# A change to a kernel

A Trainium2 kernel in raw Bass. Each change is traced through the code before it is run; then its result is given, and at the end why.

## The inputs

From the reference program:

~~~python
D_MODEL = 1024
BATCH = 1
SEQ = 512
DEPTH = 2
HEAD_DIM = 64
A_HEADS = 8
A_KV_HEADS = 2
B_HEADS = 8
B_KV_HEADS = 2
IDX_HEADS = 8
IDX_DIM = 64
WINDOW = 128
BLOCK = 128
TOPK_MAX = 256
ROPE_THETA = 10000.0
D_FF = ((-(-8 * D_MODEL // 3)) + 255) // 256 * 256
ALPHA = (2.0 * DEPTH) ** 0.25
BETA = (8.0 * DEPTH) ** -0.25
A_Q = A_HEADS * HEAD_DIM
A_KV = A_KV_HEADS * HEAD_DIM
B_Q = B_HEADS * HEAD_DIM
B_KV = B_KV_HEADS * HEAD_DIM
I_Q = IDX_HEADS * IDX_DIM
I_K = IDX_DIM
I_W = IDX_HEADS
_PIECES = [A_Q, A_KV, A_KV, B_Q, B_KV, B_KV, I_Q, I_K]
SPLITS = [int(v) for v in np.cumsum(_PIECES)]
D_IN = SPLITS[-1] + I_W
kernel_name = "hybrid_swa_sink_dsa_deepnorm_adaln"
_drawn_inputs = setup_inputs
def setup_inputs(seed: int = 0) -> dict:
    key = jax.random.key(seed)
    ks = jax.random.split(key, 20)
    f32 = jnp.float32
    nrm = lambda k, shape, s: jax.random.normal(k, shape, f32) * s
    x = nrm(ks[0], (BATCH, SEQ, D_MODEL), 1.0)
    c = nrm(ks[1], (BATCH, D_MODEL), 1.0)
    offset = jax.random.randint(ks[2], (BATCH, 1), 0, 1024, dtype=jnp.int32)
    positions = offset + jnp.arange(SEQ, dtype=jnp.int32)[None, :]
    w_ada = nrm(ks[3], (DEPTH, D_MODEL, 6 * D_MODEL), 0.5 * D_MODEL ** -0.5)
    b_ada = nrm(ks[4], (DEPTH, 6 * D_MODEL), 0.01)
    col_scale = np.ones((D_IN,), np.float32)
    col_scale[SPLITS[1]:SPLITS[2]] = BETA
    col_scale[SPLITS[4]:SPLITS[5]] = BETA
    w_in = nrm(ks[5], (DEPTH, D_MODEL, D_IN), D_MODEL ** -0.5) * jnp.asarray(col_scale)
    attn_sinks = nrm(ks[6], (DEPTH, A_HEADS), 1.0)
    g_a = 1.0 + nrm(ks[7], (DEPTH, A_Q), 0.02)
    g_b = 1.0 + nrm(ks[8], (DEPTH, B_Q), 0.02)
    w_o = nrm(ks[9], (DEPTH, A_Q + B_Q, D_MODEL), BETA * (A_Q + B_Q) ** -0.5)
    ln1_g = 1.0 + nrm(ks[10], (DEPTH, D_MODEL), 0.02)
    ln1_b = nrm(ks[11], (DEPTH, D_MODEL), 0.02)
    w_gate = nrm(ks[12], (DEPTH, D_MODEL, D_FF), D_MODEL ** -0.5)
    w_up = nrm(ks[13], (DEPTH, D_MODEL, D_FF), D_MODEL ** -0.5)
    w_down = nrm(ks[14], (DEPTH, D_FF, D_MODEL), BETA * D_FF ** -0.5)
    ln2_g = 1.0 + nrm(ks[15], (DEPTH, D_MODEL), 0.02)
    ln2_b = nrm(ks[16], (DEPTH, D_MODEL), 0.02)
    return {"x": x, "c": c, "positions": positions, "w_ada": w_ada, "b_ada": b_ada,
            "w_in": w_in, "attn_sinks": attn_sinks, "g_a": g_a, "g_b": g_b, "w_o": w_o,
            "ln1_g": ln1_g, "ln1_b": ln1_b, "w_gate": w_gate, "w_up": w_up, "w_down": w_down,
            "ln2_g": ln2_g, "ln2_b": ln2_b}
def setup_inputs(seed=0):
    import zlib
    import numpy as np
    out = dict(_drawn_inputs(seed))
    spreads = {}
    factors = {'attn_sinks': 4.013, 'g_a': 6.032, 'g_b': 5.72}
    for name, (base, spread) in spreads.items():
        noise = np.random.default_rng([zlib.crc32(name.encode()), seed]).standard_normal(out[name].shape)
        drawn = base * np.exp(spread * noise) if base else spread * noise
        out[name] = __import__('jax').numpy.asarray(drawn.astype(out[name].dtype))
    for name, factor in factors.items():
        out[name] = (out[name] * factor).astype(out[name].dtype)
    return out
~~~

## The kernel

This version passes the check below. Parts that the changes do not touch are left out, as marked.

~~~python
from collections import namedtuple
from contextlib import ExitStack
import numpy as np
import concourse.bass as bass
from concourse import mybir
F32 = mybir.dt.float32
F32R = mybir.dt.float32r
I32 = mybir.dt.int32
ALU = mybir.AluOpType
ACT = mybir.ActivationFunctionType
P = 128
D_MODEL, SEQ, DEPTH = 1024, 512, 2
HD = 64
HEADS = 8
KV_HEADS = 2
PAIRS = HEADS // KV_HEADS
TOPK = min(256, SEQ // 4)
D_FF = ((-(-8 * D_MODEL // 3)) + 255) // 256 * 256
ALPHA = (2.0 * DEPTH) ** 0.25
LN_EPS, RMS_EPS = 1e-5, 1e-6
ROPE_THETA = 10000.0
T = SEQ // P
KD = D_MODEL // P
HALF = D_MODEL // 2
FC = D_FF // P
FG = (12, FC - 12)
PW = 1024
CW = (512, 328, 512, 256, 512)
CK = (2, 2, 2, 4, 2)
CP = tuple(KD // k for k in CK)
C0P = tuple(sum(CP[:c]) for c in range(5))
WO_P = sum(CP)
GU_P = (WO_P + 8, WO_P + 8 + 2 * FG[0] + FG[0])
DN_P = (GU_P[0] + 2 * FG[0], GU_P[1] + 2 * FG[1])
NP = DN_P[1] + FG[1]
RING = 4
assert NP % RING == 0 and NP == 92 and D_MODEL == 1024 and SEQ == 512
PHASES = [(C0P[c], CP[c]) for c in range(5)] + [(WO_P, 4), (WO_P + 4, 4)]
for _g in range(2):
    PHASES += [(DN_P[_g], FG[_g] // 2), (DN_P[_g] + FG[_g] // 2, FG[_g] // 2)]
WO0, WO1, DN00, DN01, DN10, DN11 = range(5, 11)
BANKS = {0: 0, 1: 4, 2: 0, 3: 0, WO0: 0, WO1: 4, DN00: 0, DN01: 4, DN10: 4, DN11: 0}
GU_BANK = (4, 0)
Run = namedtuple("Run", "l g f0 n")
RUNS = (Run(0, 1, 0, FG[1]), Run(1, 0, 4, FG[0] - 4), Run(1, 1, 0, FG[1]))
UNIT_ROWS = HALF
COLS = SEQ // 2
A_BANK, C_BANK, E_BANK, GU_TEMP = (0, 1), (5, 2), (4, 3), (6, 7)
T3_BANKS = (2, 3)
def own_units(n):
    units = [("G1", 0), ("X", 0)]
    for f in range(n):
        units += [("S4", f - 1)] if f > 0 else []
        units += [("X", f + 1)] if f + 1 < n else []
# ... lines 55 to 61 stand in the diff
SC_W = 1152
P_RING = 4
QB_BANK = 5
QB_FREE = 40
REDUCE_AT = 36
PAIRS_FROM = 48
PT_RING = 4
DVE_HEADS = (3, 7)
LAG_T, LAG_V = 3, 5
LAG_NORM, LAG_ROOT, LAG_SCALE, LAG_Y, LAG_SPLIT = 6, 7, 8, 11, 12
QB_FRONT = 3
QB_STEPS = (None,) * QB_FRONT + (1,) + tuple(4 + 5 * n // 2 for n in range((T - 1) * CP[4]))
ROPE_AT = tuple(QB_STEPS[CP[4] * t + CP[4] - 1] + 2 for t in range(T))
QB_AT = (9, 21, 30, 45)
ASIDE = range(2 * KD + 4, 3 * KD)
WO_AT = (42, 47, 52, 57)
GATE_AT = 63
GAIN_AT = (39, 44, 49, 54, 58, 60, 62, 64)
AFFINE_AT = (4, 8, 18, 28)
EARLY_ROUNDS = 2
INDEX_ROUNDS = 3
ROUNDS_AT = {1: [5 * n // 2 for n in range(TOPK // 8 - EARLY_ROUNDS)],
             2: [8, 12, 16, 19, 24, 26, 29] + [39, 41, 43, 46, 48, 50, 52],
             3: [1 + 13 * n // 4 for n in range(TOPK // 8 - EARLY_ROUNDS - INDEX_ROUNDS)]}
ROUND_TILES = {i: [t for t in IDX_TILES if i in ROUNDS_AT[t]] for i in range(64)}
MASKS_AT = {36: (1,), 41: (3,), 54: (2,)}
SH1, SC1, SH2, SC2, GT1, GT2 = range(6)
ADA_ORDER = ((0, SH1), (0, SC1), (0, SH2), (0, GT1), (0, SC2), (1, SH1), (1, SC1), (1, SH2), (1, SC2),
             (0, GT2), (1, GT1), (1, GT2))
ADA_COLUMNS = 8
SUM_FIRST = ((1, 3, 5, 7), (8, 9, 10))
VECTOR_FIRST = ((0, 2, 4, 6), (11, 12, 13, 14, 15))
MOD_WIDE = (P, 64)
TAKEN = -3.3e38
CUT = -3.1e38
NEG = -1.0e38
def keys_of(unit):
    kind, t = unit
    lo = max(t - 1, 0) * P if kind == "A" else 0
    return lo, (t + 1) * P
def build_trunk(nc, x, x_t, c_col, positions, inv_freq, weights, w_ada, b_ada, b_gate, ln_col, ln_row, sinks, g_col, out):
    with ExitStack() as ctx:
        def sb(name, shape, dt=F32, on=ctx):
            return on.enter_context(nc.sbuf_tensor(name, shape, dt))
        def sem(name):
            return ctx.enter_context(nc.semaphore(name))
        bank = [ctx.enter_context(nc.psum_tensor(f"bank{i}", [P, 512], F32)) for i in range(8)]
        w_raw = sb("w_raw", [P, RING, PW])
        w_hi = sb("w_hi", [P, RING, PW], F32R)
        w_lo = sb("w_lo", [P, RING, PW], F32R)
        xs = sb("xs", [P, T, D_MODEL])
        with ExitStack() as behind:
            hT_hi_raw = sb("hT_hi_raw", [P, KD, SEQ], on=behind)
            hT_lo_raw = sb("hT_lo_raw", [P, KD, SEQ], on=behind)
            t4_lo = sb("t4_lo", [P, KD // 2, COLS], F32R, on=behind)
            sb("ada_slots", [P, RING - 2, PW], on=behind)
            t1_lo_slot = sb("t1_lo_slot", [P, KD // 2, COLS], F32R, on=behind)
            t4_hi = sb("t4_hi", [P, KD // 2, COLS], F32R, on=behind)
            t1_hi_acc = sb("t1_hi_acc", [P, KD // 2, COLS], F32R, on=behind)
            t2_hi = sb("t2_hi", [P, KD // 2, COLS], F32R, on=behind)
            sb("gate_row", [P, PW], on=behind)
            t1_hi_row = sb("t1_hi_row", [P, KD // 2, COLS], F32R, on=behind)
            t1_lo_row = sb("t1_lo_row", [P, KD // 2, COLS], F32R, on=behind)
        hT_hi = sb("hT_hi", [P, KD, SEQ], F32R)
        hT_lo = sb("hT_lo", [P, KD, SEQ], F32R)
        scratch = sb("scratch", [P, PW])
        ada_w = sb("ada_w", [P, RING, PW])
        ada_acc = sb("ada_acc", [P, 2, PW])
        gt_row = sb("gt_row", [P, D_MODEL])
        g_row = sb("g_row", [P, D_MODEL])
        b_row = sb("b_row", [P, D_MODEL])
        ident = sb("ident", [P, P])
        ones = sb("ones", [P, P])
        band = sb("band", [P, 2 * P])
        cos_t = sb("cos_t", [P, T, HD])
        sin_t = sb("sin_t", [P, T, HD])
        cc = sb("cc", [P, 2, KD])
        modb = sb("modb", [P, 6 * DEPTH, KD])
        mod = sb("mod", [P, 6 * DEPTH, KD])
        mod_sum = sb("mod_sum", [P, KD])
# ... lines 142 to 254 left out
        sink_diff = sem("sink_diff")
        sink_exp = sem("sink_exp")
# ... lines 257 to 282 left out
        mod_summed = sem("mod_summed")
        mod_reduced = sem("mod_reduced")
        gate_in = [sem("gate_in0"), sem("gate_in1")]
        gt_spread = sem("gt_spread")
        gt_taken = sem("gt_taken")
        dve_step = sem("dve_step")
        rope_angle = sem("rope_angle")
        rope_table = sem("rope_table")
        t_raw = sem("t_raw")
        t_step = sem("t_step")
        t_hi_ready = sem("t_hi_ready")
        t_lo_ready = sem("t_lo_ready")
        weights_summed = sem("weights_summed")
        unit_hi = sem("unit_hi")
        unit_lo = sem("unit_lo")
        p1_done = sem("p1_done")
        p2_done = sem("p2_done")
        p3_done = sem("p3_done")
        p4_done = sem("p4_done")
        p5_done = sem("p5_done")
        p6_done = sem("p6_done")
        p7_done = sem("p7_done")
        c_seeded = sem("c_seeded")
        p16_taken = sem("p16_taken")
        p167_taken = sem("p167_taken")
        x_summed = sem("x_summed")
        gate2_summed = sem("gate2_summed")
        up2_summed = sem("up2_summed")
        silu1_done = sem("silu1_done")
        gu1_ready = sem("gu1_ready")
        def mod_column(g, k, n):
            b, at = (2 + k // 4, (k % 4) * P) if g == 0 else (6, k * 64)
            return bank[b][:, at:at + n]
        def ring_place(n):
            return n if n < ASIDE[0] else n - len(ASIDE)
        def ring_lap(n):
            return (ring_place(n) - 2 * KD) // RING + 1
        def columns_to(g):
            return sum(v not in (GT1, GT2) for _, v in ADA_ORDER[:g + 1])
        def acc_of(g):
            return g % 2 if g < 5 else int(g not in (9, 11))
        def converted(l, p):
            return l * NP + p + 1
        def used(l, p):
            return RING + l * NP + p + 1
        def gained(p):
            l, j = p // NP, (p % NP - WO_P) % 4
            return [(slice(kk * 512, (kk + 1) * 512), gcol[:, l, j // 2, (2 * j + kk) % 4:(2 * j + kk) % 4 + 1])
                    for kk in range(2)]
        def slot(l, p):
            return (l * NP + p) % RING
        def place(q, t):
            return WO0_ORDER.index(t) if q == WO0 else t
        def wait_phase(eng, l, q, t):
            if place(q, t) < T - 1:
                eng.wait_ge(tile_done, l * 33 + 3 * q + place(q, t) + 1)
            else:
                eng.wait_ge(piece_used, used(l, PHASES[q][0] + PHASES[q][1] - 1))
        def dve_chunks(stage, t):
            return 0 if stage > 0 and t < 2 else 4
        def scaled_dve(stage, t):
            return t + 1 if stage == 0 else T + 2 * (stage - 1) + max(t - 1, 0)
        def x_columns(stage, t, b0, k):
            if stage == 0:
                return xs[:, t, k * P:(k + 1) * P]
            return bank[b0 + 2 * (t % 2) + k // 4][:, (k % 4) * P:(k % 4 + 1) * P]
        def h_part(stage, t):
            return gt_row if stage == 0 and t % 2 else scratch
        def parts_free(eng, stage, t):
            back = 2 if stage == 0 else 1
            if stage > 0 or t >= back:
                eng.wait_ge(h_hi, at_tile(stage, t) - back)
                eng.wait_ge(h_lo, at_tile(stage, t) - back)
        def at_tile(stage, t):
            return T * stage + t + 1
        def at_chunk(l, c, t):
            return 20 * l + 4 * c + t + 1
        def at_evac(l, c, t):
            return at_chunk(l, c, t) - T
        def at_roped(l, c, t):
            return (12 * l if c % 2 == 0 else 8 * l) + 4 * (c // 2) + t + 1
        def at_head(l, u, h):
            return 64 * l + 8 * u + h + 1
        def at_unit(l, u):
            return 8 * l + u + 1
        def at_z(l, q, t):
            return 24 * l + 4 * (q - WO0) + t + 1
        def rs_index(l, r):
            return 16 * l + r
        def qk_bank(c, t):
            return {0: 4 + t, 2: (4, 6, 7, 4)[t], 4: 2}[c]
        def index_bank(h):
            return bank[4 + (h + 2) % 4]
        def run_of(l, g):
            return next((r for r in RUNS if (r.l, r.g) == (l, g)), None)
        def earlier(r):
            return RUNS[:RUNS.index(r)]
        def at_f(r, f):
            return sum(e.n for e in earlier(r)) + f + 1
        def at_p3(r, f):
            return sum(e.n - 1 for e in earlier(r)) + f + 1
        def at_own(r, kind, f):
            return sum(len(own_units(e.n)) for e in earlier(r)) + own_units(r.n).index((kind, f)) + 1
        def at_sum(r, kind, f):
            return sum(2 * e.n for e in earlier(r)) + 2 * f + SUMS.index(kind) + 1
        def gate_piece(r, f):
            return GU_P[r.g] + 2 * (r.f0 + f)
        def up_piece(r, f):
            return gate_piece(r, f) + 1
        def done_before(r):
            return gu_before(r.l, r.g) + r.f0
        def place7(r, kind, f):
            last = f == r.n - 1
            at = {"G1": (0, (f + 1) % 2), "U2": (3, 1) if last else (0, (f + 1) % 2), "S2": (1, 0), "G2": (1, 1),
                  "S3": (2, 0), "S1": (2, 1), "S4": (1, 0) if last else (3, 0)}[kind]
            return (at[0] + slot(r.l, gate_piece(r, 0))) % RING, at[1]
        def unit_in(w, r, kind, f):
            s, half = place7(r, kind, f)
            return w[:, s, half * HALF:(half + 1) * HALF]
        def both_in(w, r, kind, f):
            return w[:, place7(r, kind, f)[0], :]
        def y_views(r, f, w):
            halves = w_raw[:].rearrange("p s (two n) -> p (s two) n", two=2)
            g1, u2 = 2 * slot(r.l, gate_piece(r, f)), 2 * slot(r.l, up_piece(r, f - 1)) + 1
            first = "G1" if g1 < u2 else "U2"
            src = halves[:, min(g1, u2):max(g1, u2) + 1:abs(u2 - g1), :]
            assert place7(r, first, f if first == "G1" else f - 1)[1] == 0
            return src, both_in(w, r, "G1", f).rearrange("p (two n) -> p two n", two=2)
        def raw_ready(eng, l, p):
            eng.wait_ge(raw_in[slot(l, p)], 16 * ((l * NP + p) // RING + 1))
        def gu_before(l, g):
            return l * FC + g * FG[0]
        def s_bank(n):
            return bank[3 + n % 2] if n < QB_FREE else bank[(QB_BANK, 3, 4)[(n - QB_FREE) % 3]]
        def on_dve(u, h):
            return u >= 6 and h in DVE_HEADS
        dve_heads = 2 * len(DVE_HEADS)
        def wait_pT(eng, l, u, h):
            flat = [(a, b) for a in range(8) for b in range(HEADS) if (a, b) <= (u, h)]
            n_dve = sum(on_dve(a, b) for a, b in flat)
            if on_dve(u, h):
                eng.wait_ge(pT_dve, l * dve_heads + n_dve)
            else:
                eng.wait_ge(pT_act, l * (64 - dve_heads) + len(flat) - n_dve)
        def back(u, h, n):
            i = 8 * u + h - n
            return None if i < 0 else (i // 8, i % 8)
        def rope_views(c, t):
            heads = (8, 4, 8, 2, 8)[c]
            v = pk[:, t, 0:heads * HD] if c in (1, 3) else pq[:, (c // 2) % 2, t, :]
            parts = scratch if c % 2 == 0 else gt_row
            return heads, [a.rearrange("p (h d) -> p h d", h=heads)
                           for a in (v, parts[:, 0:heads * HD], parts[:, 512:512 + heads * HD])]
        def rotate(engine, c, t, src=None):
            heads, (v, a, b) = rope_views(c, t)
            if src is not None:
                v = src[:].rearrange("p (h d) -> p h d", h=heads)
            def over_heads(table):
                return table[:, t, :].unsqueeze(1).to_broadcast([P, heads, HD])
            halves = [x.rearrange("p h (two n) -> p h two n", two=2) for x in (v, b, over_heads(sin_t))]
            engine.tensor_tensor(halves[1], halves[0][:, :, ::-1, :], halves[2], ALU.mult)
            return engine.tensor_tensor(a, v, over_heads(cos_t), ALU.mult)
        def rotate_sum(engine, c, t):
            _, (v, a, b) = rope_views(c, t)
            return engine.tensor_tensor(v, a, b, ALU.add)
        block = ctx.enter_context(nc.Block())
        @block.sync
        def _(sp):
# ... lines 451 to 475 left out
        def _(pool):
# ... lines 477 to 658 left out
        def _(pe):
# ... lines 660 to 912 left out
            def pair_scores(l, u, h):
                t = UNITS[u][1]
# ... lines 915 to 922 left out
            def head_scores(l, u, h):
                kind, t = UNITS[u]
                lo, hi = keys_of(UNITS[u])
# ... lines 926 to 935 left out
                if kind == "B" and h == 0:
# ... lines 937 to 939 left out
                a = int(kind == "A")
                pe.matmul(s_bank(n)[:, 0:hi - lo], qT[:, a, h // 2, t * P:(t + 1) * P],
                          kT[:, a, h % 2, lo:hi], start=True, stop=True).then_inc(scored, 1)
            def transpose_p(l, u, h):
                lo, hi = keys_of(UNITS[u])
# ... lines 945 to 952 left out
            def head_values(l, u, h):
                kind, t = UNITS[u]
                lo, hi = keys_of(UNITS[u])
# ... lines 956 to 961 left out
                v = v_a if kind == "A" else v_b
# ... lines 963 to 992 left out
            def out_first(l, t):
                p0, n = PHASES[WO0]
                pe.wait_ge(yT_lo, at_unit(l, UNITS.index(("B", t))))
# ... lines 996 to 1318 left out
        def _(act):
# ... lines 1320 to 1332 left out
                act.wait_ge(x_transposed, at_tile(stage, t))
                if stage == 0:
                    act.wait_ge(x_in[t], 16)
                parts_free(act, stage, t)
                if t == 0 and stage % 2 == 1:
                    act.wait_ge(yT_lo, at_unit(stage // 2, 7))
                    act.wait_ge(gt_taken, 2 * (stage // 2) + 1)
                elif t == 0 and stage > 0:
                    act.wait_ge(gt_taken, stage)
                for k in range(dve_chunks(stage, t), KD):
                    m = nc.scalar.activation(h_part(stage, t)[:, k * P:(k + 1) * P],
                                             x_columns(stage, t, b0, k), ACT.Identity, scale=hcoef[:, stage, 0, k:k + 1],
                                             bias=hcoef[:, stage, 1, k:k + 1])
                m.then_inc(h_scaled_act, 1)
                convert(stage // 2, upto)
                act.wait_ge(h_scaled_act, at_tile(stage, t))
                act.wait_ge(h_scaled_dve, scaled_dve(stage, t))
                nc.scalar.activation(hT_hi[:, :, t * P:(t + 1) * P],
                                     h_part(stage, t)[:].rearrange("p (k s) -> p k s", k=KD), ACT.Copy)\
                    .then_inc(h_hi, 1)
            def evacuate(l, c, t):
                wait_phase(act, l, c, t)
                src = bank[QB_BANK if c == 4 else BANKS[c] + t]
                if c in (0, 2, 4):
                    if l == 0 and c == 2:
                        act.wait_ge(aside_summed, 3)
                    if l > 0 and c == 0:
                        act.wait_ge(qk_transposed, at_chunk(l - 1, 4, t))
                    elif l > 0 and c == 2:
                        act.wait_ge(p_transposed, 64 * l)
                    nc.scalar.activation(pq[:, (c // 2) % 2, t, :], src[:], ACT.Copy).then_inc(proj_evac, 1)
                elif c == 1:
                    if l > 0:
                        act.wait_ge(qk_transposed, at_chunk(l - 1, 3, t))
                    for d in range(2):
                        nc.scalar.activation(pk[:, t, d * HD:(d + 1) * HD], src[:, 0:HD], ACT.Copy)
                    nc.scalar.activation(pk[:, t, P:2 * P], src[:, HD:HD + P], ACT.Copy)
                    nc.scalar.activation(v_b[:, t, 0:P], src[:, HD + P:HD + 2 * P], ACT.Copy)
                    nc.scalar.activation(v_b[:, t, P:P + HD], src[:, HD + P:2 * HD + P], ACT.Copy)
                    nc.scalar.activation(wi[:, t, :], src[:, HD + 2 * P:HD + 2 * P + HEADS], ACT.Copy,
                                         scale=HEADS ** -0.5 * HD ** -0.5).then_inc(proj_evac, 1)
                else:
                    act.wait_ge(qk_transposed, at_chunk(l, 1, t))
                    nc.scalar.activation(pk[:, t, 0:P], src[:, 0:P], ACT.Copy)
                    nc.scalar.activation(v_a[:, t, 0:P], src[:, P:2 * P], ACT.Copy)
                    nc.scalar.activation(v_a[:, t, P:P + HD], src[:, P:P + HD], ACT.Copy).then_inc(proj_evac, 1)
            def scale_aside(i):
                act.wait_ge(aside_in[i], 16)
                nc.scalar.activation(aside[i], aside[i], ACT.Copy, scale=cc[:, 1, 4 + i:5 + i]).then_inc(aside_scaled, 1)
            def copy_q(l, c, t):
                act.wait_ge(qk_transposed, at_chunk(l, c, t))
                if c == 4 and t == 0:
                    act.wait_ge(idx_scored, 24 * (l + 1))
                nc.scalar.activation(qT[:, (c // 2) % 2, :, t * P:(t + 1) * P],
                                     bank[qk_bank(c, t)][:].rearrange("p (j s) -> p j s", j=4), ACT.Copy)\
                    .then_inc(qk_ready, 1)
            def copy_keys(l, c):
                act.wait_ge(qk_transposed, at_chunk(l, c, T - 1))
                if c == 1:
                    nc.scalar.activation(kiT[:], bank[4][:], ACT.Copy).then_inc(qk_ready, 1)
                for g in range(KV_HEADS):
                    half = slice(g * HD, (g + 1) * HD)
                    nc.scalar.activation(kT[half, c // 2, g, :], bank[5 if c == 1 else 0][half, :], ACT.Copy)\
                        .then_inc(qk_ready, 1 if (c, g) == (1, 0) else 2)
            def relu(l, i, h):
                act.wait_ge(idx_scored, 24 * l + 8 * i + h + 1)
                part = index_bank(h)[:, 0:(IDX_TILES[i] + 1) * P]
                nc.scalar.activation(part, part, ACT.Relu).then_inc(relu_done, 1)
            def exponential(l, u, h):
                lo, hi = keys_of(UNITS[u])
                n = 8 * u + h
                act.wait_ge(masked, at_head(l, u, h))
                p = prob[:, n % P_RING, 0:hi - lo]
                nc.scalar.activation(p, p, ACT.Exp, scale=-1.0, bias=nmax[:, u % 2, h:h + 1],
                                     accum_out=rowsum[:, u % 2, h:h + 1]).then_inc(probs, 1)
            def copy_p(l, u, h):
                lo, hi = keys_of(UNITS[u])
                act.wait_ge(p_transposed, at_head(l, u, h))
                if before := back(u, h, PT_RING):
                    act.wait_ge(av_done, at_head(l, *before))
                nc.scalar.activation(pT[:, h % PT_RING, 0:hi - lo], bank[6 + h % 2][:, 0:hi - lo], ACT.Copy)\
                    .then_inc(pT_act, 1)
            def sink_weight(l, u):
                act.wait_ge(sink_diff, 4 * l + u + 1)
                nc.scalar.activation(es[:, u % 2, :], es[:, u % 2, :], ACT.Exp).then_inc(sink_exp, 1)
            def square_y(l, u):
                act.wait_ge(y_normed, at_unit(l, u))
                nc.scalar.activation(bank[u % 2][:], y[:, u % 2, :], ACT.Square, scale=512 ** -0.5,
                                     accum_out=mean_sq[:, u % 2, :]).then_inc(y_squared, 1)
            def scale_y(l, u):
                n = rs_index(l, u)
                act.wait_ge(rs_done, n + 1)
                act.wait_ge(y_squared, at_unit(l, u))
                nc.scalar.activation(y[:, u % 2, :], y[:, u % 2, :], ACT.Copy, scale=rs_out[:, n:n + 1])\
                    .then_inc(y_ready, 1)
            def split_y(l, u):
                kind, t = UNITS[u]
                act.wait_ge(y_transposed, at_unit(l, u))
                k0 = 0 if kind == "A" else 4
                nc.scalar.activation(hT_hi[:, k0:k0 + 4, t * P:(t + 1) * P],
                                     bank[2][:].rearrange("p (k s) -> p k s", k=4), ACT.Copy).then_inc(yT_hi, 1)
            def attention(l):
                for i in range(64 + LAG_SPLIT):
                    if 0 <= i - LAG_T < 64:
                        u, h = (i - LAG_T) // 8, (i - LAG_T) % 8
                        if not on_dve(u, h):
                            copy_p(l, u, h)
                    if i < 64:
                        exponential(l, i // 8, i % 8)
                        u, h = i // 8, i % 8
                        if h == 7 and UNITS[u][0] == "A":
                            sink_weight(l, u)
                    if i - 1 in QB_STEPS[CP[4] - 1::CP[4]]:
                        evacuate(l, 4, QB_STEPS.index(i - 1) // CP[4])
                    for lag, part in ((LAG_NORM, square_y), (LAG_SCALE, scale_y), (LAG_SPLIT, split_y)):
                        if (i - lag) % 8 == 7 and i > lag:
                            part(l, (i - lag) // 8)
                    if i in QB_AT:
                        copy_q(l, 4, QB_AT.index(i))
                    if i in WO_AT:
                        convert(l, WO_P + WO_AT.index(i) + 1)
            def feed(l, g):
                p0 = GU_P[g]
                f0 = gu_before(l, g)
                s0 = slot(l, p0)
                with act.Fori(0, FG[g] // 2) as i:
                    for f in range(2):
                        act.wait_ge(piece_used, i * 4 + used(l, p0 + 2 * f))
                        nc.scalar.activation(silu_g[:, f, :], bank[GU_BANK[g] + 2 * f][:], ACT.Silu)\
                            .then_inc(gate_read, 1)
                        for j in (2 * f + 4, 2 * f + 5):
                            s = (s0 + j) % RING
                            act.wait_ge(raw_in[s], i * 16 + 16 * ((l * NP + p0 + j) // RING + 1))
                            act.wait_ge(piece_used, i * 4 + (l * NP + p0 + j + 1))
                            nc.scalar.activation(w_hi[:, s, :], w_raw[:, s, :], ACT.Copy).then_inc(hi_ready, 1)
                        act.wait_ge(gu_ready, i * 2 + (f0 + f + 1 + 2))
                        nc.scalar.activation(gu_hi[:, bass.ds(i * 2 + f, 1), :], gu[:, f:f + 1, :], ACT.Copy)\
                            .then_inc(gu_hi_ready, 1)
                conv[0] += 4 * (FG[g] // 2)
            def split_input(l, n):
                act.wait_ge(t_raw, 4 * l + T_ORDER.index(n) + 1)
                if n == 3 and l > 0:
                    act.wait_ge(piece_used, used(l, gate_piece(run_of(l, 0), 0) - 1))
                    for half in range(2):
                        m = nc.scalar.activation(t3_part(hT_hi, half), t3_raw(half), ACT.Copy)
                    m.then_inc(t_hi_ready, 1)
                    return
                if n == 0 and l > 0:
                    act.wait_ge(gt_spread, 2 * l + 2)
                hi, raw = ((t1_hi[l][:], t1_b[l]), (t2_hi[:], t2_b), (t4_hi[:], t4_b),
                           (hT_hi[(slice(None),) + b12], hT_lo_raw[(slice(None),) + b12]))[n]
                nc.scalar.activation(hi, raw, ACT.Copy).then_inc(t_hi_ready, 1)
            def feed_seven(r):
                def entry(f, s):
                    if f == 0:
                        act.wait_ge(piece_used, used(r.l, gate_piece(r, 0) - RING + s))
                def first_unit():
                    raw_ready(act, r.l, gate_piece(r, 0))
                    entry(0, 0)
                    nc.scalar.activation(unit_in(w_hi, r, "G1", 0), w_raw[:, slot(r.l, gate_piece(r, 0)), 0:HALF], ACT.Copy)\
                        .then_inc(unit_hi, 1)
                def y_unit(f):
                    raw_ready(act, r.l, up_piece(r, f - 1))
                    raw_ready(act, r.l, gate_piece(r, f))
                    act.wait_ge(p1_done, at_f(r, f - 1))
                    if f >= 2:
                        act.wait_ge(p4_done, at_f(r, f - 2))
# ... lines 1500 to 1716 left out
        def _(dve):
# ... lines 1718 to 1831 left out
                    dve.wait_ge(h_lo, at_tile(0, T - 1))
                else:
                    dve.wait_ge(roped, at_roped(0, 0, t) - 1)
                rotate(nc.vector, 0, t, bank[BANKS[0] + t]).then_inc(rotated, 1)
                dve.wait_ge(rotated, at_roped(0, 0, t))
                rotate_sum(nc.vector, 0, t).then_inc(roped, 1)
            def add_index_head(l, i, h):
                t = IDX_TILES[i]
                w = (t + 1) * P
                n = 24 * l + 8 * i + h
                dve.wait_ge(relu_done, n + 1)
                part = index_bank(h)[:, 0:w]
                sc = scores[:, SC_AT[t]:SC_AT[t] + w]
                weight = wi[:, t, h:h + 1]
                if h == 0:
                    nc.vector.tensor_scalar(sc, part, weight, None, ALU.mult).then_inc(idx_acc, 1)
                else:
                    nc.vector.scalar_tensor_tensor(out=sc, in0=part, scalar=weight, in1=sc, op0=ALU.mult, op1=ALU.add)\
                        .then_inc(idx_acc, 1)
                dve.wait_ge(idx_acc, n + 1)
                if h == HEADS - 1:
                    own = scores[:, SC_AT[t] + t * P:SC_AT[t] + w]
                    step(nc.vector.tensor_tensor(own, own, band[:, P:2 * P], ALU.add))
                    top_step[t] = steps[0]
            def top_max(t):
                sc = scores[:, SC_AT[t]:SC_AT[t] + (t + 1) * P]
                dve.wait_ge(dve_step, top_step[t])
                nc.vector.max(top8[:, t, :], sc).then_inc(dve_step, 1)
                steps[0] += 1
                top_step[t] = steps[0]
            def top_replace(t):
                sc = scores[:, SC_AT[t]:SC_AT[t] + (t + 1) * P]
                dve.wait_ge(dve_step, top_step[t])
                nc.vector.match_replace(out=sc, in_to_replace=top8[:, t, :], in_values=sc, imm_value=TAKEN)\
                    .then_inc(dve_step, 1)
                steps[0] += 1
                top_step[t] = steps[0]
            def top_rounds(r0, r1):
                for r in range(r0, r1):
                    for t in IDX_TILES:
                        top_max(t)
                    for t in IDX_TILES:
                        top_replace(t)
            def top_mask(t):
                sc = scores[:, SC_AT[t]:SC_AT[t] + (t + 1) * P]
                dve.wait_ge(dve_step, top_step[t])
                step(nc.vector.tensor_scalar(sc, sc, CUT, NEG, ALU.is_gt, ALU.mult))
            def mask_scores(l, u, h):
                kind, t = UNITS[u]
                lo, hi = keys_of(UNITS[u])
                n = 8 * u + h
                dve.wait_ge(scored, at_head(l, u, h))
                if n >= P_RING:
                    dve.wait_ge(p_transposed, at_head(l, u, h) - P_RING)
                else:
                    dve.wait_ge(qk_transposed, at_chunk(l, 2, T - 1))
                if h == 0 and u >= 2:
                    dve.wait_ge(probs, at_head(l, u - 2, 7))
                if kind == "A":
                    mask = band[:] if t > 0 else band[:, P:2 * P]
                    start = nsink[:, l, h:h + 1]
                else:
                    mask = scores[:, SC_AT[t]:SC_AT[t] + hi - lo] if t > 0 else band[:, P:2 * P]
                    start = 3.0e38
                nc.vector.tensor_tensor_reduce(out=prob[:, n % P_RING, 0:hi - lo], in0=s_bank(n)[:, 0:hi - lo],
                                               in1=mask, scale=-(HD ** -0.5), scalar=start, op0=ALU.add,
                                               op1=ALU.min, accum_out=nmax[:, u % 2, h:h + 1]).then_inc(masked, 1)
            def copy_p(l, u, h):
                lo, hi = keys_of(UNITS[u])
                dve.wait_ge(p_transposed, at_head(l, u, h))
                if before := back(u, h, PT_RING):
                    dve.wait_ge(av_done, at_head(l, *before))
                nc.vector.tensor_copy(pT[:, h % PT_RING, 0:hi - lo], bank[6 + h % 2][:, 0:hi - lo]).then_inc(pT_dve, 1)
            def sink_difference(l, u):
                dve.wait_ge(masked, at_head(l, u, 7))
                nc.vector.tensor_tensor(es[:, u % 2, :], nmax[:, u % 2, :], nsink[:, l, :], ALU.subtract)\
                    .then_inc(sink_diff, 1)
            def norm_y(l, u):
                kind, t = UNITS[u]
                b = u % 2
                dve.wait_ge(probs, at_head(l, u, 7))
                total = rowsum[:, b, :]
                if kind == "A":
                    dve.wait_ge(sink_exp, 4 * l + u + 1)
                    step(nc.vector.tensor_tensor(es[:, b, :], rowsum[:, b, :], es[:, b, :], ALU.add))
                    total = es[:, b, :]
                step(nc.vector.reciprocal(recip[:, b, :], total))
                dve.wait_ge(av_done, at_head(l, u, 7))
                if u >= 2:
                    dve.wait_ge(y_transposed, at_unit(l, u - 2))
                nc.vector.tensor_tensor(y[:, b, :].rearrange("p (h d) -> p h d", h=HEADS),
                                        bank[b][:].rearrange("p (h d) -> p h d", h=HEADS),
                                        recip[:, b, :].unsqueeze(2).to_broadcast([P, HEADS, HD]), ALU.mult)\
                    .then_inc(y_normed, 1)
            def ask_root(l, u):
                n = rs_index(l, u)
                dve.wait_ge(y_squared, at_unit(l, u))
                nc.vector.tensor_scalar(rs_in[:, n:n + 1], mean_sq[:, u % 2, :], RMS_EPS, None, ALU.add)\
                    .then_inc(rs_asked, 1)
            def split_y(l, u):
                kind, t = UNITS[u]
                k0 = 0 if kind == "A" else 4
                dve.wait_ge(yT_hi, at_unit(l, u))
                cols = slice(t * P, (t + 1) * P)
                nc.vector.tensor_tensor(hT_lo[:, k0:k0 + 4, cols], bank[2][:].rearrange("p (k s) -> p k s", k=4),
                                        hT_hi[:, k0:k0 + 4, cols].bitcast(F32), ALU.subtract).then_inc(yT_lo, 1)
            def residual(l, q, t, first):
                half = (q - WO0) % 2
                cols = slice(half * HALF, (half + 1) * HALF)
                wait_phase(dve, l, q, t)
                if q == WO0 and l > 0:
                    dve.wait_ge(affine_done, at_tile(2 * l - 1, t))
                elif q == WO0:
                    dve.wait_ge(x_rows_in[t], 16)
                nc.vector.tensor_tensor(ztmp[:], bank[BANKS[q] + t][:], gt_row[:, cols], ALU.mult)\
                    .then_inc(z_done, 1)
                dve.wait_ge(z_done, at_z(l, q, place(q, t)))
                step(nc.vector.scalar_tensor_tensor(out=xs[:, t, cols], in0=xs[:, t, cols],
                                                    scalar=ALPHA if first else 1.0, in1=ztmp[:],
                                                    op0=ALU.mult, op1=ALU.add))
                if q in (WO0, WO1, DN10, DN11):
                    steps[0] += 1
                    nc.vector.bn_stats(stats[:, t, half, :], xs[:, t, cols]).then_inc(dve_step, 1)
            def moments(l, second, t):
                r = rs_index(l, 8 + 4 * second + t)
                dve.wait_ge(dve_step, steps[0])
                step(nc.vector.bn_aggr(mean_var[:, t, :], stats[:, t, :, :]))
                nc.vector.tensor_scalar(rs_in[:, r:r + 1], mean_var[:, t, 1:2], LN_EPS, None, ALU.add)\
                    .then_inc(rs_asked, 1)
            def normalise(l, second, t):
                r = rs_index(l, 8 + 4 * second + t)
                dve.wait_ge(rs_done, r + 1)
                nc.vector.tensor_scalar(xs[:, t, :], xs[:, t, :], mean_var[:, t, 0:1], rs_out[:, r:r + 1],
                                        ALU.subtract, ALU.mult).then_inc(xhat_ready, 1)
            def output_tile(t):
                r = rs_index(DEPTH - 1, 12 + t)
                dve.wait_ge(row_in, 32 * 2 * DEPTH)
                for half in range(2):
                    cols = slice(half * HALF, (half + 1) * HALF)
                    m = nc.vector.scalar_tensor_tensor(out=xs[:, t, cols], in0=xs[:, t, cols],
                                                       scalar=mean_var[:, t, 0:1], in1=g_row[:, cols],
                                                       op0=ALU.subtract, op1=ALU.mult)
                    if t == T - 1 and half == 0:
                        dve.wait_ge(last_root, 1)
                        nc.vector.reciprocal(rs_out[:, r:r + 1], rs_out[:, r:r + 1]).then_inc(rs_done, 1)
                step(m)
                dve.wait_ge(rs_done, r + 1)
                for half in range(2):
                    cols = slice(half * HALF, (half + 1) * HALF)
                    nc.vector.scalar_tensor_tensor(out=xs[:, t, cols], in0=xs[:, t, cols],
                                                   scalar=rs_out[:, r:r + 1], in1=b_row[:, cols],
                                                   op0=ALU.mult, op1=ALU.add).then_inc(out_ready, 1)
            def last_tiles(l, q, b0):
                second = int(q == DN11)
                stage = 2 * l + 1 + second
                pieces = (l, GU_P[0]) if q == WO1 else (l + 1, 0)
                def convert_next(n):
                    convert(pieces[0], pieces[1] + n)
                for t in range(T):
                    residual(l, q, t, not second)
                    moments(l, second, t)
                    if t == T - 1:
                        convert_next(2)
                    normalise(l, second, t)
                    if 0 < t < T - 1:
                        split_h(stage, t - 1)
                    if t == T - 2:
# ... lines 1999 to 2054 left out
            def attention(l):
                for i in range(64 + LAG_SPLIT):
# ... lines 2057 to 2060 left out
                    if i < 64:
                        u, h = i // 8, i % 8
                        mask_scores(l, u, h)
                        if h == 7 and UNITS[u][0] == "A":
# ... lines 2065 to 2501 left out
    before = np.concatenate([np.stack([one, zero])[None], rows[:-1]])
# ... lines 2503 to 2527 left out
~~~

## The check

Each version is built for the chip and then run in the instruction-level simulator with its race detector on. The run must end, and the outputs must be finite and agree with the reference within bounds. A version can fail by a data race, a semaphore race, a deadlock, NaN or inf, wrong values, a read of memory that it has not written, or a refusal by the build. The simulator fills memory that was never written with NaN and refuses most reads of bytes that still belong to an earlier tile. The race detector takes semaphore waits and drains, with what follows from them, as order. Queue order serves between TensorE's matmuls and transposes, except in the row-tile case below; on another engine it does not order a compute instruction's write after an earlier compute instruction's read, whatever the distance. It also counts as data races, when nothing orders them, two engines on one PSUM bank and 32-partition quadrant, reads included; two matmuls from different row tiles of one tiling mode into one bank and quadrant; and two Pool instructions in which different Q7 cores both read or both write the same 16 partitions, the cores being counted from each operand's start partition. A wait on an engine's compute instruction covers its earlier compute instructions. Most reads of SBUF or PSUM bytes last written under another tensor's name are refused, padding included.

## Change 1, to the kernel above

~~~diff
--- before.py
+++ after.py
@@ -55,7 +55,7 @@
     return units + [("S4", n - 1)]
 T_ORDER = (0, 1, 2, 3)
 SUMS = ("S2", "S4")
-UNITS = [("A", t) for t in range(T)] + [("B", 0), ("B", 1), ("B", 3), ("B", 2)]
+UNITS = [("A", 0), ("A", 1), ("B", 0), ("A", 2), ("A", 3), ("B", 1), ("B", 3), ("B", 2)]
 IDX_TILES = (3, 2, 1)
 WO0_ORDER = (0, 3, 1, 2)
 SC_AT = (None, 0, 256, 640)
~~~

### Trace

1. The diff has one hunk, the `UNITS` list. Old order: A0 A1 A2 A3 B0 B1 B3 B2. New order: A0 A1 B0 A2 A3 B1 B3 B2. So u=2 is ("B",0), u=3 is ("A",2), u=4 is ("A",3); u=0, 1, 5, 6, 7 are unchanged. It touches everything indexed by u, among it `qT`/`kT` selection, `s_bank`, `prob`, `es`, `nmax`, `rowsum`, `y`, the hT rows written by `split_y`, and the semaphores `masked`, `probs`, `sink_diff`, `sink_exp`. No shape or allocation changes.

2. Are B0's queries ready at head 16? `copy_q(l, 4, t)` writes `qT[:, 0, ...]`, the index for which `a = int(kind == "A")` is 0. `QB_AT` is (9, 21, 30, 45), so tile 0 is copied at ACT step 9, before `exponential` of head 16. The PE wait under `if kind == "B" and h == 0` is left out. B keys come from `copy_keys(l, 1)` and `v_b` from `evacuate` of chunk 1, both earlier chunks.

3. Does B0 need an index mask not yet made? `mask_scores` takes `scores` only `if t > 0`; for t=0 it takes `band[:, P:2 * P]`. B1, B3 and B2 stay at u=5, 6, 7, with masks at steps 36, 41, 54 against heads beginning at 40, 48, 56. This closes on those numbers.

4. Can an early y split overwrite hT columns that chunk 4 still reads? `QB_STEPS` begins None, None, None, 1, then 4, 6, 9, 11, 14, 16, 19, 21, 24, 26, 29, 31. Tile 0 ends at step 1, tile 2 at 21, tile 3 at 31. Splits lag by 12: B0 at 23+12=35, A2 at 31+12=43, A3 at 39+12=51. Each comes after its tile's projection, and tile columns are disjoint. No overlap appears here.

5. Do the sink semaphores still count correctly? The DVE producer `sink_difference` ends in `.then_inc(sink_diff, 1)`, called where `h == 7 and UNITS[u][0] == "A"`. That is one increment per A unit, four per layer. The ACT consumer does `act.wait_ge(sink_diff, 4 * l + u + 1)`, using u itself. In the old order A units had u = 0..3, so targets 1, 2, 3, 4 matched their counts.
   New order, l=0: u=0 waits for 1 with count 1; u=1 waits for 2 with count 2; u=2 is B, with neither call. At u=3 DVE brings the count to 3, while ACT waits for 0+3+1 = 4. At u=4 it would wait for 5 with at most 4 from the layer.

6. Can DVE supply the fourth increment while ACT sits in `sink_weight(0, 3)`? That increment is in `sink_difference(0, 4)`, behind `masked >= at_head(0, 4, 7)` = 40, so head n=39 must be masked. ACT stands at i=31: it has issued `exponential` for head 31, and head 32 is next on its stream, behind the wait.
   `mask_scores` waits `p_transposed >= at_head - P_RING`. Head 35 needs 32, which heads 0..31 can give. Head 36 needs 33, i.e. head 32 transposed. Head 32's probabilities come from ACT's `exponential(0, 4, 0)`, not issued; the transpose of them is in left-out lines, but `prob` only becomes probabilities through that activation. DVE therefore stops at or before head 36, short of 39.

7. Could other increments lift `sink_diff`? Its only printed producer is `sink_difference`; l=1 calls come after all of l=0's attention. The DVE side repeats the fault: `norm_y` for u=3 waits `sink_exp >= 4`, whereas `sink_weight` would have incremented `sink_exp` at most three times by then, and the third call, for u=3, is the blocked one.

8. Does anything fail sooner? The `es` and `y` slots go by u%2: `es` slot 1 is used by u=1 then u=3 as before, slot 0 by u=0 then u=4, farther apart. B0 reads `rowsum` directly through `total = rowsum[:, b, :]`. Operands keep their engines and memories, and widths shrink to 128 for B0 in the same buffers. The early reads for B0 in step 2 are covered in the printed order.

9. Weighing: the reordering of data looks orderly, but the sink waits count unit positions while their increments count A units. At layer 0, unit 3, ACT waits for 4 with 3 available, and the fourth depends on ACT. That cycle is independent of schedule. The forecast is a deadlock in layer 0's attention, about head 31 on ACT and by head 36 on DVE.

Verdict before the run: it deadlocks (chance of passing: 2 in 100).

### Result

The version deadlocked.

~~~text
DeadlockException: Deadlock detected!
simulate(): machine quiescent with 18 timeline(s) still parked — deadlock:
  Core 0: DVE waits for PE, PE waits for ACT, ACT waits for DVE.
  The program has branches, so an instruction said to be still to come may never run.
  Core 0: DVE is stuck at I-12424 (EventSemaphore, just before kernel.py:1896): scored (Sem166) is 35 and must be >= 36. PE I-1923 (Matmult, kernel.py:941) would add 1, but comes 9 instructions after I-1911, where PE is stuck; 92 more instructions would add to it.
  Core 0: PE is stuck at I-1911 (Matmult, kernel.py:950): pT_act (Sem172) is 29 and must be >= 30. ACT I-9653 (Activation, kernel.py:1413) would add 1, but comes 4 instructions after I-9647, where ACT is stuck; 90 more instructions would add to it.
  Core 0: ACT is stuck at I-9647 (Activation, kernel.py:1417): sink_diff (Sem169) is 3 and must be >= 4. DVE I-12460 (TensorTensor, kernel.py:1907) would add 1, but comes 25 instructions after I-12424, where DVE is stuck; 4 more instructions would add to it.
  Co
~~~

## Trying a fix

Steps 5 to 7 found this. ACT's `sink_diff` at 3, needing 4, is `sink_weight` at u=3; DVE lacks `scored` 36 (at 35), PE lacks `pT_act` 30 (at 29). Both sink waits must count A units: `norm_y` has the same slip on `sink_exp`.

~~~diff
--- before.py
+++ after.py
@@ -1414,5 +1414,5 @@
                     .then_inc(pT_act, 1)
             def sink_weight(l, u):
-                act.wait_ge(sink_diff, 4 * l + u + 1)
+                act.wait_ge(sink_diff, 4 * l + UNITS[u][1] + 1)
                 nc.scalar.activation(es[:, u % 2, :], es[:, u % 2, :], ACT.Exp).then_inc(sink_exp, 1)
             def square_y(l, u):
@@ -1913,5 +1913,5 @@
                 total = rowsum[:, b, :]
                 if kind == "A":
-                    dve.wait_ge(sink_exp, 4 * l + u + 1)
+                    dve.wait_ge(sink_exp, 4 * l + t + 1)
                     step(nc.vector.tensor_tensor(es[:, b, :], rowsum[:, b, :], es[:, b, :], ALU.add))
                     total = es[:, b, :]
~~~

The A units still come in tile order, so tile + 1 is each unit's increment number: A2 waits for 3 and A3 for 4, and layer 1 adds 4. Both waits still cover their own unit's `es` data. The remaining risk is a left-out wait, such as the one before B's first head, that counts on the old order and could now show as a race. The printed slots and splits stay ordered, so a pass is likely. Chance of passing: 85 in 100.

The patched version passed the check.

The run confirms that both waits together let the program finish with correct values; it tests neither alone, and nothing was run on a chip. The patch cures the fault and gives up neither overlap nor any part of the new order. `UNITS[u][1] + 1` and `t + 1` equal the count while A units stand in tile order, as they do here. The forecast's left-out wait showed no fault.

## Why change 1 failed

A threshold must be high enough to cover the increment that the wait needs, and no higher than what can arrive while the waiter stands still. Here only A units increment. Before the change A units filled positions 0 to 3, so `u + 1` was also their count, and that coincidence alone protected both sink waits.

A chip would be harmed too: the Trainium skill on debugging hangs lists unsatisfiable semaphore waits as a cause of hangs.

The trace in hindsight. The forecast of a deadlock was right. Step 5 decided it, and steps 6 and 7 hold in their conclusion that no other increment can free ACT. Step 6 left DVE's stop as "at or before head 36"; the message places it at head 35. Step 6 is also false at "which heads 0..31 can give": PE is stuck inside `transpose_p`, wanting head 29's copy. By the bank `6 + h % 2`, that is likely the transpose of head 31 (those lines are left out), so `p_transposed` cannot reach 32. The step's "head 32 is next on its stream" leaves out that `copy_p` of head 29 comes before head 32's `exponential` on ACT; that copy is what PE wants.

Step 8 is false at "widths shrink to 128 for B0": B0 was already 128 wide. Unit 2 goes from 256 to 128 and unit 4 grows from 128 to 256.

Steps 2 and 3 rest partly on left-out lines (the PE wait for B heads, the code that uses `MASKS_AT`), as does the `sink_difference` call site in step 5. The patched version's pass settles the data doubts of steps 2 to 4 for the checker.

To carry over. When a unit list of several kinds is reordered, recount each semaphore that only one kind increments, and check that its wait thresholds still fit that count; a threshold made from the position in the list fits only where the two agree.
